# A change to a kernel

A Trainium2 kernel in Tile. Each change is traced through the code before it is run; then its result is given, and at the end why.

## The inputs

From the reference program:

~~~python
D_MODEL = 1024
BATCH = 1
SEQ = 512
DEPTH = 2
MIX_WIDTH = D_MODEL
CONV_A_WIDTH = MIX_WIDTH // 4
DIFF_WIDTH = MIX_WIDTH // 2
CONF_WIDTH = MIX_WIDTH - CONV_A_WIDTH - DIFF_WIDTH
N_DIFF_HEADS = 4
DIFF_HEAD_DIM = DIFF_WIDTH // (2 * N_DIFF_HEADS)
DIFF_V_DIM = 2 * DIFF_HEAD_DIM
SHORT_CONV_K = 3
CONF_CONV_K = 31
ROPE_THETA = 10000.0
Q_BLOCK = 128
FFN_HIDDEN = -(-8 * D_MODEL // (3 * 256)) * 256
RMS_EPS = 1e-6
LN_EPS = 1e-5
IN_SPLITS = [CONV_A_WIDTH, CONV_A_WIDTH, CONV_A_WIDTH,
             DIFF_WIDTH, DIFF_WIDTH, DIFF_WIDTH,
             2 * CONF_WIDTH]
IN_WIDTH = sum(IN_SPLITS)
DEPTH_2 = 1
CHUNK = 64
EPS = 1e-6
A_HEADS = 8
A_DK = 128
A_DV = 128
A_QK = A_HEADS * A_DK
A_VW = A_HEADS * A_DV
CONV_K = 4
A_CONV_CH = 2 * A_QK + A_VW
B_HEADS = 16
B_DH = 64
B_W = B_HEADS * B_DH
BAND_CHUNKS = 8
BAND_LEN = (BAND_CHUNKS + 1) * CHUNK
MAX_REL = 256
N_REL = (CHUNK - 1) + MAX_REL + 1
MEM_LEN = 256
M_HEADS = 4
M_DH = D_MODEL // M_HEADS
def setup_inputs(seed=0):
    out = dict(first_inputs(seed))
    for name, value in second_inputs(seed + 1).items():
        if name != "x":
            out[name + "_2"] = value
    return out
def setup_inputs(seed=0):
    import zlib
    import numpy as np
    out = dict(_drawn_inputs(seed))
    spreads = {}
    factors = {'glu_b': 4.56,
     'conf_ln_g': 4.948,
     'conf_ln_b': 4.841,
     'diff_subln_g': 3.403,
     'ffn_norm_g': 2.713,
     'norm_mix_2': 4.711,
     'head_norm_2': 8.0,
     'norm_xattn_2': 8.0,
     'norm_mem_2': 8.0,
     'norm_ffn_2': 15.004,
     'norm_final_2': 7.963}
    for name, (base, spread) in spreads.items():
        noise = np.random.default_rng([zlib.crc32(name.encode()), seed]).standard_normal(out[name].shape)
        drawn = base * np.exp(spread * noise) if base else spread * noise
        out[name] = __import__('jax').numpy.asarray(drawn.astype(out[name].dtype))
    for name, factor in factors.items():
        out[name] = (out[name] * factor).astype(out[name].dtype)
    return out
~~~

## The kernel

This version passes the check below. Parts that the changes do not touch are left out, as marked.

~~~python
import math
from contextlib import ExitStack
import numpy as np
import concourse.bass as bass
import concourse.tile as tile
from concourse import mybir
F32 = mybir.dt.float32
F32R = mybir.dt.float32r
I32 = mybir.dt.int32
AF = mybir.ActivationFunctionType
ALU = mybir.AluOpType
AX = mybir.AxisListType
PSUM = bass.MemoryType.PSUM
DRAM = bass.MemoryType.DRAM
MULT, ADD, SUB, MAX, MIN = ALU.mult, ALU.add, ALU.subtract, ALU.max, ALU.min
P = 128
S = 512
NT = 4
D = 1024
KT = 8
FF = 2816
NF = FF // P
NEG = -1e30
NSLOT = 8
NMID = 3
WBUF = 2
COLS = {}
def _col_layout():
    off = 0
    def add(name, n):
        nonlocal off
        COLS[name] = (off, n)
        off += n
    for l in range(2):
        add(f"mix_g{l}", 8)
        add(f"glu_b{l}", 4)
        add(f"dw_w{l}", 62)
        add(f"dw_b{l}", 2)
        add(f"ln_g{l}", 2)
        add(f"ln_b{l}", 2)
# ... lines 41 to 54 left out
    add("sgn", 1)
    COLS["_n"] = (off, 0)
_col_layout()
class Builder:
    def __init__(self, nc, tc, ctx, A):
        self.nc, self.tc, self.A = nc, tc, A
        ep = ctx.enter_context
        self.big = ep(tc.tile_pool(name="big", bufs=NSLOT))
        self.mp = ep(tc.tile_pool(name="mid", bufs=NMID))
        self.wp = ep(tc.tile_pool(name="wp", bufs=WBUF))
        self.cp = ep(tc.tile_pool(name="cp", bufs=1))
        self.tp = ep(tc.tile_pool(name="tp", bufs=6))
        self.sp = ep(tc.tile_pool(name="sp", bufs=4))
        self.pp = ep(tc.tile_pool(name="pp", bufs=1, space=PSUM))
        self.dp = ep(tc.tile_pool(name="dp", bufs=1, space=DRAM))
    def slot(self, name, dt=F32):
        return self.big.tile([P, 4096], dt, tag="S", name=name)
    def mid(self, name, dt=F32):
        return self.mp.tile([P, 2560], dt, tag="M", name=name)
    def t(self, name="t"):
        return self.tp.tile([P, S], F32, tag="t", name=name)
    def col(self, n, name, bufs=None):
        if bufs != 1:
            assert n <= 8
            return self.sp.tile([P, 8], F32, tag="c8", name=name, bufs=13)[:, :n]
        return self.sp.tile([P, n], F32, tag=name, name=name, bufs=1)
    def sq128(self, name):
        return self.sp.tile([P, P], F32, tag="q", name=name, bufs=5)
    def ps(self, tag, name="ps"):
        return self.pp.tile([P, S], F32, tag=tag, name=name, bufs={"pj": 3, "sc": 2, "tr": 2, "o": 1}[tag])
    def c(self, name, i=0, n=1, rows=P):
        off, _ = COLS[name]
        return self.cols[:rows, off + i:off + i + n]
    def tt(self, out, a, b, op, eng=None):
        (eng or self.nc.vector).tensor_tensor(out, a, b, op=op)
    def ts(self, out, a, s1, op0, s2=None, op1=None, eng=None):
        e = eng or self.nc.vector
        if op1 is None:
            e.tensor_scalar(out, a, s1, None, op0=op0)
        else:
            e.tensor_scalar(out, a, s1, s2, op0=op0, op1=op1)
    def stt(self, out, a, s, b, op0, op1):
        self.nc.vector.scalar_tensor_tensor(out, a, s, b, op0=op0, op1=op1)
    def act(self, out, a, f, **kw):
        self.nc.scalar.activation(out, a, f, **kw)
    def cpy(self, out, a, scale=None):
        if scale is None:
            self.nc.scalar.activation(out, a, AF.Copy)
        else:
            self.nc.scalar.activation(out, a, AF.Copy, scale=scale)
    def split(self, hi, lo, src, scale=None):
        if scale is None:
            self.cpy(hi, src)
            self.tt(lo, src, hi.bitcast(F32), SUB)
        else:
            self.cpy(hi, src, scale)
            self.stt(lo, src, scale, hi.bitcast(F32), MULT, SUB)
    def wload(self, src, n=1024):
        nc = self.nc
        raw = self.wp.tile([P, 1024], F32, tag="raw", name="raw")
        hi = self.wp.tile([P, 1024], F32R, tag="hi", name="hi")
        lo = self.wp.tile([P, 1024], F32R, tag="lo", name="lo")
        nc.sync.dma_start(raw[:, :n], src)
        self.split(hi[:, :n], lo[:, :n], raw[:, :n])
        return hi, lo
    def mm3(self, out, lh, ll, rh, rl, start, stop, **kw):
        mm = self.nc.tensor.matmul
        mm(out, lh, rh, start=start, stop=False, **kw)
        mm(out, lh, rl, start=False, stop=False, **kw)
        mm(out, ll, rh, start=False, stop=stop, **kw)
    def proj(self, src, xh, xl, n=S):
        hi, lo = self.wload(src)
        ps = self.ps("pj", "pj")
        for k in range(KT):
            w = slice(k * P, (k + 1) * P)
            self.mm3(ps[:, :n], hi[:, w], lo[:, w], xh[:, k, :n], xl[:, k, :n], k == 0, k == KT - 1)
        return ps
    def proj_tok(self, src, xh, xl, ntok=NT):
        pss = [self.ps("pj", "pv") for _ in range((ntok + 1) // 2)]
        for half in range(2):
            hi, lo = self.wload(src[:, half * 1024:(half + 1) * 1024])
            for kk in range(4):
                k = half * 4 + kk
                w = slice(kk * 256, (kk + 1) * 256)
                for t in range(ntok):
                    tk = slice(t * P, (t + 1) * P)
                    o = pss[t // 2][:, (t % 2) * 256:(t % 2) * 256 + 256]
                    self.mm3(o, xh[:, k, tk], xl[:, k, tk], hi[:, w], lo[:, w], k == 0 and t % 2 == 0, k == KT - 1 and t % 2 == 1, skip_group_check=True)
        return pss
    def consts(self):
        nc, A, cp = self.nc, self.A, self.cp
        self.ident = cp.tile([P, P], F32, name="ident")
        self.ones = cp.tile([P, P], F32, name="ones")
        self.gmask = cp.tile([P, P], F32, name="gmask")
        self.cols = cp.tile([P, COLS["_n"][0]], F32, name="cols")
        self.mhalf = cp.tile([P, 1], F32, name="mhalf")
        self.phalf = cp.tile([P, 1], F32, name="phalf")
        self.hpi = cp.tile([P, 1], F32, name="hpi")
        nc.scalar.dma_start(self.cols, A["cols"])
        nc.scalar.dma_start(self.ident, A["ident"])
        nc.scalar.dma_start(self.gmask, A["gmask"])
        nc.vector.memset(self.ones, 1.0)
        nc.vector.memset(self.mhalf, -0.5)
        nc.vector.memset(self.phalf, 0.5)
        nc.vector.memset(self.hpi, math.pi / 2)
    def identb(self, n=NT):
        return self.ident.unsqueeze(1).to_broadcast([P, n, P])
    def tri(self, t, n=NT):
        return t[:, :n * P].rearrange("p (t c) -> p t c", c=P)
    def powc(self, out, a, e):
        n = a.shape[-1]
        self.nc.gpsimd.tensor_tensor(out, a, e.to_broadcast([P, n]), op=ALU.pow)
    def diag_cols(self, ps, n=NT):
        tmp = self.t("dgx")
        self.tt(self.tri(tmp, n), self.tri(ps, n), self.identb(n), MULT)
        c = self.col(n, "dgc")
        self.nc.vector.tensor_reduce(c, self.tri(tmp, n), axis=AX.X, op=ADD)
        return c
    def bcast_cols(self, c, n=NT, name="rb"):
        dg = self.t("dg")
        self.tt(self.tri(dg, n), self.identb(n), c.unsqueeze(2).to_broadcast([P, n, P]), MULT)
        ps = self.ps("tr", "rbp")
        self.nc.tensor.matmul(ps[:, :n * P], self.ones, dg[:, :n * P], start=True, stop=True)
        rb = self.cp.tile([P, S], F32, tag="rb", name=name, bufs=2)
        self.cpy(rb[:, :n * P], ps[:, :n * P])
        return rb
    def colsum(self, sq, n=NT):
        ps = self.ps("tr", "css")
        self.nc.tensor.matmul(ps[:, :n * P], self.ones, sq[:, :n * P], start=True, stop=True)
        return self.diag_cols(ps, n)
    def rstd(self, c, dim, eps, name, n=NT):
        e = self.col(n, name + "e")
        self.ts(e, c, 1.0 / dim, MULT, eps, ADD)
        r = self.col(n, name)
        self.powc(r, e, self.mhalf)
        return r
    def prep(self, m, X, xh, xl, g, sq):
        x = X[:, m]
        self.split(xh[:, m], xl[:, m], x, g)
        if m == 0:
            self.act(sq, x, AF.Square)
        else:
            q = self.t("sqt")
            self.act(q, x, AF.Square)
            self.tt(sq, sq, q, ADD)
    def norm_bcast(self, sq, name="rb"):
        r = self.rstd(self.colsum(sq), D, 1e-6, "rs")
        return self.bcast_cols(r, name=name), r
    def new_x(self):
        xh = self.slot("xh", F32R).rearrange("p (k s) -> p k s", k=KT)
        xl = self.slot("xl", F32R).rearrange("p (k s) -> p k s", k=KT)
        return xh, xl
    def sqt(self):
        return self.cp.tile([P, S], F32, tag="sq", name="sq", bufs=1)
    def start(self):
        nc, A = self.nc, self.A
        X = self.slot("X").rearrange("p (k s) -> p k s", k=KT)
        for k in range(KT):
            nc.gpsimd.dma_start(X[:, k], A["xT"][:, k])
        self.X = X
        self.consts()
        xh, xl = self.new_x()
        sq = self.sqt()
        for m in range(KT):
            self.prep(m, X, xh, xl, self.c("mix_g0", m), sq)
        self.xh, self.xl = xh, xl
        self.rb, self.rcol = self.norm_bcast(sq)
    def rope_tables(self):
        nc, A = self.nc, self.A
        self.cs = self.dp.tile([2, P, S], F32, name="cs")
        pi = self.tp.tile([P, S], I32, tag="t", name="posi")
        nc.gpsimd.dma_start(pi, A["pos"][0:1, :].to_broadcast([P, S]))
        ang, k, r = self.t("ang"), self.t("kq"), self.t("rr")
        nc.vector.tensor_copy(ang, pi)
# ... lines 229 to 234 left out
        for i in range(4):
            if i < 3:
                e = math.floor(math.log2(rest)) - 7
                part = math.floor(rest / 2.0 ** e) * 2.0 ** e
            else:
                part = rest
            self.stt(r, k, -part, src, MULT, ADD)
            rest, src = rest - part, r
        lim = 3.1415925
# ... lines 244 to 246 left out
        self.ts(sn, sn, self.c("sgn"), MULT)
        self.stt(r, r, -1.0, r, MULT, MAX)
        self.act(cs, r, AF.Sin, bias=self.hpi, scale=-1.0)
        nc.gpsimd.dma_start(self.cs[0], cs)
        nc.gpsimd.dma_start(self.cs[1], sn)
    def lambdas(self):
        nc, A = self.nc, self.A
        lt = self.t("lamt")
        nc.gpsimd.dma_start(lt, A["lam"][0:1, :].to_broadcast([P, S]))
        self.nlam = []
        s = self.cp.tile([P, 4], F32, name="lams")
        tmp = self.t("lamp")
        for l in range(2):
            for i in range(2):
                b = l * 256 + i * 128
                nc.vector.tensor_tensor_reduce(out=tmp[:, 0:64], in0=lt[:, b:b + 64], in1=lt[:, b + 64:b + 128], scale=1.0,
                                               scalar=0.0, op0=MULT, op1=ADD, accum_out=s[:, 2 * l + i:2 * l + i + 1])
        self.act(s, s, AF.Exp)
        for l in range(2):
            li = 0.8 - 0.6 * math.exp(-0.3 * l)
            nl = self.cp.tile([P, 1], F32, name=f"nlam{l}")
# ... lines 268 to 270 left out
    def mix1(self, l):
        nc, A = self.nc, self.A
        xh, xl, rb = self.xh, self.xl, self.rb
        W = lambda u: A[f"w_in{l}"][u]
        aux = self.mid("aux")
        cosr, sinr = aux[:, 0:512], aux[:, 512:1024]
        caus = aux[:, 1024:1536]
        acc = [aux[:, 1536 + 512 * i:2048 + 512 * i] for i in range(2)]
        nc.scalar.dma_start(cosr, self.cs[0])
        nc.scalar.dma_start(sinr, self.cs[1])
        nc.scalar.dma_start(caus, A["caus"])
        vs = self.mid("vs")
        v = vs[:, 0:2048].rearrange("p (t e) -> p t e", t=NT)
        zc = [vs[:, 2048:2560], self.t("zc1")]
        yh, yl = self.new_x()
        hw = self.col(62, "hw", 1)
        self.ts(hw, self.c(f"dw_w{l}", 0, 62), 0.5, MULT)
        hb = self.col(2, "hb", 1)
        self.ts(hb, self.c(f"glu_b{l}", 2, 2), 0.5, MULT)
        gs = self.col(1, "gs", 1)
        self.ts(gs, self.c(f"sub_g{l}"), 0.2 + 0.6 * math.exp(-0.3 * l) if l else 0.8, MULT)
        assert abs((1.0 - (0.8 - 0.6 * math.exp(-0.3 * l))) - (0.2 + 0.6 * math.exp(-0.3 * l))) < 1e-12
        hlg = self.col(4, "hlg", 1)
        self.ts(hlg, self.cols[:, COLS[f"ln_g{l}"][0]:COLS[f"ln_g{l}"][0] + 4], 0.5, MULT)
        def conf_in(i):
            pv = self.proj(W(14 + i), xh, xl)
            pg = self.proj(W(16 + i), xh, xl)
            cv, cg = self.t("cv"), self.t("cg")
            self.tt(cv, pv, rb, MULT)
            self.ts(cv, cv, self.c(f"glu_b{l}", i), ADD)
            self.tt(cg, pg, rb, MULT)
            self.act(cg, cg, AF.Tanh, bias=hb[:, i:i + 1], scale=0.5)
            self.stt(zc[i], cg, 1.0, cv, ADD, MULT)
        def conf_conv(i):
            w = lambda d: hw[:, i * 31 + 30 - d:i * 31 + 31 - d]
            self.ts(acc[i], zc[i], w(0), MULT, self.c(f"dw_b{l}", i), ADD)
            for d in range(1, 31):
                self.stt(acc[i][:, d:], zc[i][:, :S - d], w(d), acc[i][:, d:], MULT, ADD)
        qk = {}
        def rope(pr, a, m, u):
            if pr not in qk:
                qk[pr] = self.slot("qk", F32R).rearrange("p (a h m s) -> p a h m s", a=2, h=2, m=2)
            dst = qk[pr][:, a]
            ps = self.proj(W(u), xh, xl)
            raw, sw = self.t("rraw"), self.t("rsw")
            self.cpy(raw, ps)
            for b in range(2):
                nc.gpsimd.dma_start(sw[64 * b:64 * b + 32], raw[64 * b + 32:64 * b + 64])
                nc.gpsimd.dma_start(sw[64 * b + 32:64 * b + 64], raw[64 * b:64 * b + 32])
            self.tt(raw, raw, cosr, MULT)
            self.tt(sw, sw, sinr, MULT)
            self.tt(raw, raw, sw, ADD)
            self.split(dst[:, 0, m], dst[:, 1, m], raw)
        def vproj(c):
            pss = self.proj_tok(A[f"w_v{l}"][c], xh, xl)
            for t in range(NT):
                self.cpy(v[:, t, c * 256:(c + 1) * 256], pss[t // 2][:, (t % 2) * 256:(t % 2) * 256 + 256],
                         self.rcol[:, t:t + 1])
        st = {}
        def scores(h, t):
            n = P * (t + 1)
            r0 = 64 * (h % 2)
            rows = slice(r0, r0 + 64)
            E, L = [], self.col(2, "L", 4)
            for m in range(2):
                w = qk[h // 2]
                ps = self.ps("sc", "sc")
                tk = slice(t * P, (t + 1) * P)
                self.mm3(ps[:, :n], w[rows, 0, 0, m, tk], w[rows, 0, 1, m, tk], w[rows, 1, 0, m, :n], w[rows, 1, 1, m, :n], True, True)
                e, nm = self.t("E"), self.col(1, "nm", 5)
                nc.vector.tensor_tensor_reduce(out=e[:, :n], in0=ps[:, :n], in1=caus[:, 384 - P * t:384 - P * t + n],
                                               scale=-0.125, scalar=1e30, op0=ADD, op1=MIN, accum_out=nm)
                self.act(e[:, :n], e[:, :n], AF.Exp, bias=nm, scale=-1.0, accum_out=L[:, m:m + 1])
                E.append(e)
            R = self.col(2, "R", 4)
            nc.vector.reciprocal(R, L)
            f = self.col(1, "f", 4)
            self.stt(f, L[:, 0:1], self.nlam[l], R[:, 1:2], MULT, MULT)
            self.stt(E[0][:, :n], E[1][:, :n], f, E[0][:, :n], MULT, ADD)
            st[h, t] = (E[0], R)
        def pv(h, t, o, ss, rl):
            a, R = st.pop((h, t))
            ps = self.ps("tr", "aTp")
            for kt in range(t + 1):
                nc.tensor.transpose(ps[:, kt * P:(kt + 1) * P], a[:, kt * P:(kt + 1) * P], self.ident)
            aT = self.t("aT")
            n = P * (t + 1)
            if t % 2:
                self.cpy(aT[:, :n], ps[:, :n])
            else:
                nc.vector.tensor_copy(aT[:, :n], ps[:, :n])
            oo = o[:, t * P:(t + 1) * P]
            for kt in range(t + 1):
                nc.tensor.matmul(oo, aT[:, kt * P:(kt + 1) * P], v[:, kt, h * P:(h + 1) * P], start=kt == 0, stop=kt == t)
            nc.vector.tensor_copy(rl[:, t:t + 1], R[:, 0:1])
            junk = self.sq128("junk")
            self.act(junk, oo, AF.Square, scale=R[:, 0:1], accum_out=ss[:, t:t + 1])
        def att(h):
            o = self.ps("o", "o")
            ss, rl = self.col(4, "ss", 2), self.col(4, "rl", 2)
            for t in range(NT):
                scores(h, t)
                pv(h, t, o, ss, rl)
            r = self.rstd(ss, P, 1e-6, "ors")
            self.tt(r, r, rl, MULT)
            on = self.t("on")
            self.tt(self.tri(on), self.tri(o), r.unsqueeze(2).to_broadcast([P, NT, P]), MULT)
            ps = self.ps("tr", "yTp")
            for t in range(NT):
                nc.tensor.transpose(ps[:, t * P:(t + 1) * P], on[:, t * P:(t + 1) * P], self.ident)
            self.split(yh[:, 2 + h], yl[:, 2 + h], ps, gs)
        def branch_a(i):
            pc = self.proj(W(2 + i), xh, xl)
            ac = self.t("ac")
            self.tt(ac, pc, rb, MULT)
            px = self.proj(W(4 + i), xh, xl)
            ax = self.t("ax")
            self.tt(ax, px, rb, MULT)
            self.tt(ac, ac, ax, MULT)
            cw = lambda k: self.c(f"sc_w{l}", i * 3 + k)
            cz = self.t("cz")
            self.ts(cz, ac, cw(2), MULT)
            for d in (1, 2):
                self.stt(cz[:, d:], ac[:, :S - d], cw(2 - d), cz[:, d:], MULT, ADD)
            pb = self.proj(W(i), xh, xl)
            ab = self.t("ab")
            self.tt(ab, pb, rb, MULT)
            self.tt(cz, cz, ab, MULT)
            self.split(yh[:, i], yl[:, i], cz)
        def conf_ln():
            ps = self.ps("tr", "mup")
            for i in range(2):
                nc.tensor.matmul(ps, self.ones, acc[i], start=i == 0, stop=i == 1)
            q = []
            for i in range(2):
                self.stt(acc[i], ps, -1.0 / 256, acc[i], MULT, ADD)
                s = self.t("lnq")
                self.act(s, acc[i], AF.Square)
                q.append(s)
            self.tt(q[0], q[0], q[1], ADD)
            r = self.rstd(self.colsum(q[0]), 256, 1e-5, "lrs")
            rl = self.bcast_cols(r, name="lnb")
            for i in range(2):
                self.tt(acc[i], acc[i], rl, MULT)
                th, vv = self.t("lth"), self.t("lv")
                self.act(th, acc[i], AF.Tanh, bias=hlg[:, 2 + i:3 + i], scale=hlg[:, i:i + 1])
                self.act(vv, acc[i], AF.Identity, bias=self.c(f"ln_b{l}", i), scale=self.c(f"ln_g{l}", i))
                self.stt(vv, th, 1.0, vv, ADD, MULT)
                self.split(yh[:, 6 + i], yl[:, 6 + i], vv, 0.5)
        conf_in(0)
        conf_in(1)
        self.tt(cosr, cosr, rb, MULT)
        self.tt(sinr, sinr, rb, MULT)
        rope(0, 0, 0, 6)
        rope(0, 1, 0, 10)
        rope(0, 0, 1, 8)
        rope(0, 1, 1, 12)
        vproj(0)
        att(0)
        att(1)
        conf_conv(0)
        rope(1, 0, 0, 7)
        rope(1, 1, 0, 11)
        rope(1, 0, 1, 9)
        rope(1, 1, 1, 13)
        vproj(1)
        att(2)
        att(3)
        conf_conv(1)
        branch_a(0)
        branch_a(1)
        conf_ln()
        xh2, xl2 = self.new_x()
        sq = self.sqt()
        for m in range(KT):
            hi, lo = self.wload(A[f"w_out{l}"][m])
            ps = self.ps("pj", "pj")
            order = [0, 1, 6, 7, 2, 3, 4, 5]
            for i, k in enumerate(order):
                w = slice(k * P, (k + 1) * P)
                self.mm3(ps, hi[:, w], lo[:, w], yh[:, k], yl[:, k], i == 0, i == KT - 1)
            self.tt(self.X[:, m], self.X[:, m], ps, ADD)
            self.prep(m, self.X, xh2, xl2, self.c(f"ffn_g{l}", m), sq)
        self.xh, self.xl = xh2, xl2
        self.rb, self.rcol = self.norm_bcast(sq)
    def ffn(self, wg, wu, wd, evac, mid=None):
        xh, xl, rb = self.xh, self.xl, self.rb
        sl = [self.slot("act", F32R).rearrange("p (k s) -> p k s", k=KT) for _ in range(5)]
        sl.append(self.mid("act", F32R)[:, :2048].rearrange("p (k s) -> p k s", k=4))
        hl = [(sl[i // 8][:, i % 8], sl[(i + 1) // 8][:, (i + 1) % 8]) for i in range(0, 2 * NF, 2)]
        for f in range(NF):
            pg = self.proj(wg[f], xh, xl)
            g, th, u = self.t("g"), self.t("th"), self.t("u")
            self.tt(g, pg, rb, MULT)
            self.act(th, g, AF.Tanh, scale=0.5)
            self.stt(g, th, 1.0, g, ADD, MULT)
            pu = self.proj(wu[f], xh, xl)
            self.stt(u, pu, 0.5, rb, MULT, MULT)
            self.tt(u, u, g, MULT)
            self.split(*hl[f], u)
        if mid is not None:
            mid()
        for m in range(KT):
            ps = self.ps("pj", "pj")
            for c in range(3):
                nk = min(8, NF - 8 * c)
                hi, lo = self.wload(wd[m][:, c * 1024:c * 1024 + nk * P], nk * P)
                for k in range(nk):
                    w = slice(k * P, (k + 1) * P)
                    self.mm3(ps, hi[:, w], lo[:, w], *hl[8 * c + k], c + k == 0, c == 2 and k == nk - 1)
            evac(m, ps)
    def block1(self):
        A = self.A
        self.mix1(0)
        xh2, xl2 = self.new_x()
        sq = self.sqt()
        def evac(m, ps):
            self.tt(self.X[:, m], self.X[:, m], ps, ADD)
            self.prep(m, self.X, xh2, xl2, self.c("mix_g1", m), sq)
        self.ffn(A["w_gate0"], A["w_up0"], A["w_down0"], evac)
        self.xh, self.xl = xh2, xl2
        self.rb, self.rcol = self.norm_bcast(sq)
        self.mix1(1)
    def mem_prep(self):
        nc, A = self.nc, self.A
        mh = [self.mid("memh", F32R)[:, :2048].rearrange("p (k s) -> p k s", k=KT) for _ in range(2)]
        kp = lambda t: t.rearrange("p (k s) -> p k s", k=2)
        sq = self.t("msq")
        for i in range(4):
            x, q = self.t("mx"), self.t("mx2")
            nc.scalar.dma_start(kp(x), A["memT"][:, 2 * i:2 * i + 2])
            dst = q if i else sq
            self.act(dst, x, AF.Square)
            if i:
                self.tt(sq, sq, q, ADD)
        self.tt(sq[:, :256], sq[:, :256], sq[:, 256:], ADD)
        r = self.rstd(self.colsum(sq, 2), D, 1e-6, "mrs", 2)
        rb = self.bcast_cols(r, 2, name="mrb")
        for i in range(4):
            x = self.t("mx")
            nc.scalar.dma_start(kp(x), A["memT"][:, 2 * i:2 * i + 2])
            for j in range(2):
                k, y = 2 * i + j, x[:, 256 * j:256 * j + 256]
                self.stt(y, y, self.c("mem_g", k), rb[:, :256], MULT, MULT)
                self.split(mh[0][:, k], mh[1][:, k], y)
        self.memh = mh
    def mem_kv(self):
        nc, A = self.nc, self.A
        mh, ml = self.memh
        kv = self.slot("kv")
        k = kv[:, :2048].rearrange("p (j s) -> p j s", j=8)
        v = kv[:, 2048:].rearrange("p (t e) -> p t e", t=2)
        for u in range(8):
            ps = self.proj(A["w_mk"][u], mh, ml, 256)
            self.cpy(k[:, u], ps[:, :256])
        for c in range(4):
            ps = self.proj_tok(A["w_mv"][c], mh, ml, 2)[0]
            for t in range(2):
                self.cpy(v[:, t, c * 256:(c + 1) * 256], ps[:, t * 256:t * 256 + 256])
        self.kvd = self.dp.tile([P, 4096], F32, name="kvd")
        nc.gpsimd.dma_start(self.kvd, kv)
    def boundary(self, sq, sqg):
        nc = self.nc
        X = self.X
        rf = self.rstd(self.colsum(sq), D, 1e-6, "rf")
        c2 = self.colsum(sqg)
        e = self.col(4, "e2")
        self.tt(e, c2, rf, MULT)
        self.tt(e, e, rf, MULT)
        r2 = self.rstd(e, D, 1e-6, "r2")
        self.tt(r2, r2, rf, MULT)
        rbt = self.bcast_cols(r2, name="rbt")
        rbf = self.bcast_cols(rf, name="rbf")
        gg = self.col(8, "gg", 1)
        self.tt(gg, self.c("fin_g", 0, 8), self.c("mix2_g", 0, 8), MULT)
        xh, xl = self.new_x()
        for m in range(KT):
            h = self.t("h")
            self.stt(h, X[:, m], gg[:, m:m + 1], rbt, MULT, MULT)
            self.split(xh[:, m], xl[:, m], h)
        for m in range(KT):
            self.stt(X[:, m], X[:, m], self.c("fin_g", m), rbf, MULT, MULT)
        self.xd = self.dp.tile([P, KT, S], F32, name="xd")
        nc.gpsimd.dma_start(self.xd, X)
        self.xh, self.xl = xh, xl
    def gdn(self):
        nc, A = self.nc, self.A
        xh, xl = self.xh, self.xl
        mm = nc.tensor.matmul
        H = 8
        hcv = self.cp.tile([P, 96], F32, name="hcv")
        self.ts(hcv, self.c("conv2", 0, 96), 0.5, MULT)
        hnh = self.col(1, "hnh", 1)
        self.ts(hnh, self.c("hn"), 0.5, MULT)
        hi, lo = self.wload(A["w_ab"], 512)
        ps = self.ps("pj", "pj")
        for k in range(KT):
            w = slice(k * 64, (k + 1) * 64)
            self.mm3(ps[0:64], hi[:, w], lo[:, w], xh[:, k], xl[:, k], k == 0, k == KT - 1)
        al, na, e, z, z2 = [self.t(n)[0:8] for n in ("al", "na", "ae", "az", "az2")]
        self.ts(al, ps[0:8], self.c("dtb", rows=8), ADD)
        self.stt(na, al, -1.0, al, MULT, MIN)
        self.act(e, na, AF.Exp)
        self.ts(z, e, 2.0, ADD)
# ... lines 575 to 578 left out
        for d in (13, 11, 9, 7, 5, 3):
            self.stt(e, e, 1.0 / d, z2, ADD, MULT)
        self.stt(z, e, 1.0, z, ADD, MULT)
        self.ts(al, al, 0.0, MAX)
        self.stt(z, z, 2.0, al, MULT, ADD)
        nea = self.col(1, "nea", 1)
        self.act(nea[0:8], self.c("alog", rows=8), AF.Exp)
        self.ts(z, z, nea[0:8], MULT, -1.0, MULT)
        rows = self.slot("rows")
        rm = rows[0:8, 2048:2560]
        nc.scalar.dma_start(rm, A["rmask"])
        ra, rbt = rows[:, 0:512], rows[0:32, 512:1024]
        nc.gpsimd.memset(ra, 0.0)
        nc.gpsimd.memset(rbt, 0.0)
        G = ra[0:8]
        nc.vector.tensor_tensor_scan(G, rm, z, 0.0, op0=MULT, op1=ADD)
        vw = lambda a: a.rearrange("p (t f c) -> p t f c", t=4, f=2)
        Gv = vw(G)
        L1, L2 = Gv[:, :, 0, 63:64], Gv[:, :, 1, 63:64]
        b64 = lambda a: a.to_broadcast([8, 4, 64])
        Gf, rem, fe = ra[32:40], ra[64:72], ra[96:104]
        g2 = rows[0:8, 1024:1536]
        r2 = rows[0:8, 1536:2048]
        nc.vector.tensor_copy(vw(g2)[:, :, 0], Gv[:, :, 0])
        self.tt(vw(g2)[:, :, 1], Gv[:, :, 1], b64(L1), ADD)
        self.stt(vw(r2)[:, :, 0], Gv[:, :, 0], -1.0, b64(L1), MULT, ADD)
        self.ts(vw(r2)[:, :, 1], Gv[:, :, 1], -1.0, MULT)
        nc.vector.tensor_copy(Gf, g2)
        nc.vector.tensor_copy(rem, r2)
        fw = rows[0:8, 2560:3072]
        for f in range(2):
            self.tt(vw(fw)[:, :, f], vw(r2)[:, :, f], b64(L2), ADD)
        nc.vector.tensor_copy(fe, fw)
        nc.vector.tensor_copy(rbt[0:8], ps[32:40])
        gl = self.col(4, "gl", 1)
        self.tt(gl[0:8].unsqueeze(2), L1, L2, ADD)
        self.act(gl[0:8], gl[0:8], AF.Exp)
        gd = self.dp.tile([8, 2, S], F32, name="gd")
        gld = self.dp.tile([8, 4], F32, name="gld")
        nc.gpsimd.dma_start(gd[:, 0], G)
        nc.gpsimd.dma_start(gd[:, 1], g2)
        nc.gpsimd.dma_start(gld, gl[0:8])
        egl = self.cp.tile([P, 32], F32, name="egl")
        nc.gpsimd.dma_start(egl, gld.rearrange("h t -> (h t)").unsqueeze(0).to_broadcast([P, 32]))
        pA = self.ps("tr", "pA")
        for t in range(NT):
            nc.tensor.transpose(pA[:, t * P:(t + 1) * P], ra[:, t * P:(t + 1) * P], self.ident)
        pA = self.tri(pA)
        cst = self.cp.tile([P, 5, 4, 8], F32, name="cst")
# ... lines 628 to 633 left out
        pB = self.ps("tr", "pB")
# ... lines 635 to 638 left out
        self.act(ebc, ebc, AF.Exp, scale=-1.0)
        def conv(u, ch, dst):
            ps = self.proj(A["w_gd"][u], xh, xl)
            raw, acc = self.t("craw"), self.t("cacc")
            self.cpy(raw, ps)
            w = lambda d: hcv[:, ch * 4 + 3 - d:ch * 4 + 4 - d]
            self.cpy(acc, ps, w(0))
            for d in range(1, 4):
                self.stt(acc[:, d:], raw[:, :S - d], w(d), acc[:, d:], MULT, ADD)
            self.act(raw, acc, AF.Tanh)
            self.stt(dst, raw, 1.0, acc, ADD, MULT)
        kT = self.slot("kT").rearrange("p (h s) -> p h s", h=H)
        Dm = self.slot("Dm").rearrange("p (b c) -> p b c", b=32)
        C = self.slot("C").rearrange("p (b c) -> p b c", b=32)
        nk = self.cp.tile([P, H, 4], F32, name="nk")
        fc = self.cp.tile([P, H, 4], F32, name="fc")
# ... lines 655 to 674 left out
            pk = self.ps("sc", "kk")
# ... lines 676 to 679 left out
        dC = self.dp.tile([32, 4, 32, 32], F32, name="dC")
        dX = self.dp.tile([32, 4, 32, 32], F32, name="dX")
# ... lines 682 to 699 left out
        XL = inv[0:64, 0:1024].rearrange("p (b m) -> p b m", m=32)
        Y = self.slot("Y").rearrange("p (b c) -> p b c", b=32)
# ... lines 702 to 707 left out
            pa, pn = self.ps("sc", "pa"), self.t("pn")
# ... lines 709 to 714 left out
            p2 = self.ps("sc", "p2")
# ... lines 716 to 726 left out
            pa, pn = self.ps("sc", "pa"), self.t("pn")
# ... lines 728 to 735 left out
            p2 = self.ps("sc", "p2")
# ... lines 737 to 753 left out
        for h in range(H):
# ... lines 755 to 758 left out
            pv = self.ps("tr", "vtp")
# ... lines 760 to 763 left out
            pk = self.ps("tr", "ktp")
# ... lines 765 to 780 left out
            pq = self.ps("sc", "qk")
# ... lines 782 to 788 left out
            for t in range(NT):
                tk = slice(t * P, (t + 1) * P)
                R = vn[:, tk]
                if t:
                    pks = self.ps("tr", "kS")
                    mm(pks[:, :P], kT[:, h, tk], St, start=True, stop=True)
                    R = self.sq128("Rg")
                    self.stt(R, pks[:, :P], neg[:, t, h:h + 1], vn[:, tk], MULT, ADD)
                pu = self.ps("tr", "U")
                mm(pu[:, :P], Y[:, 4 * h + t], R, start=True, stop=True)
                U = self.sq128("U")
# ... lines 800 to 806 left out
                    pS = self.ps("tr", "Sn")
# ... lines 808 to 818 left out
            po = self.ps("tr", "oTp")
# ... lines 820 to 825 left out
    def band(self):
        nc, A = self.nc, self.A
        xh, xl = self.xh, self.xl
# ... lines 829 to 837 left out
        for pr in range(8):
# ... lines 839 to 843 left out
            for h in (2 * pr, 2 * pr + 1):
                r0 = 64 * (h % 2)
                rw = slice(r0, r0 + 64)
                B = self.t("B")
                nc.scalar.dma_start(B, A["relx"][h])
                nc.gpsimd.memset(B[0:64, 448:512], NEG)
                PT = self.mid("PT", F32R)
# ... lines 851 to 855 left out
                    ps = self.ps("sc", "sc")
# ... lines 857 to 864 left out
                    pt = self.ps("tr", "PTp")
# ... lines 866 to 880 left out
    def merge(self):
        nc, A = self.nc, self.A
        xh, xl = self.xh, self.xl
# ... lines 884 to 898 left out
        X = self.slot("X").rearrange("p (k s) -> p k s", k=KT)
# ... lines 900 to 907 left out
        self.xh, self.xl = xh2, xl2
# ... lines 909 to 911 left out
    def xattn(self):
        nc, A = self.nc, self.A
        xh, xl, X = self.xh, self.xl, self.X
# ... lines 915 to 922 left out
        vv = [a[:, 2048:].rearrange("p (t e) -> p t e", t=2) for a in (kvh, kvl)]
        oh, ol = self.new_x()
        for h in range(4):
# ... lines 926 to 929 left out
            PT = self.mid("xPT", F32R)[:, :2048].rearrange("p (a k s) -> p a k s", a=2, k=2)
            for t in range(NT):
                tk = slice(t * P, (t + 1) * P)
                ps = self.ps("sc", "xs")
# ... lines 934 to 944 left out
                pt = self.ps("tr", "xPTp")
# ... lines 946 to 960 left out
        self.xh, self.xl = xh2, xl2
        self.rb, self.rcol = self.norm_bcast(sq)
    def ffn_last1(self):
        A = self.A
        sq, sqg = self.sqt(), self.t("sqg")
        def evac(m, ps):
            x = self.X[:, m]
            self.tt(x, x, ps, ADD)
            for dst, sc in ((sq, None), (sqg, self.c("fin_g", m))):
                q = dst if m == 0 else self.t("sqt")
                if sc is None:
                    self.act(q, x, AF.Square)
                else:
                    self.act(q, x, AF.Square, scale=sc)
                if m:
                    self.tt(dst, dst, q, ADD)
# ... lines 977 to 983 left out
        def evac(m, ps):
            x = X[:, m]
            self.tt(x, x, ps, ADD)
            q = sq if m == 0 else self.t("sqt")
            self.act(q, x, AF.Square)
            if m:
                self.tt(sq, sq, q, ADD)
        self.ffn(A["w_gate2"], A["w_up2"], A["w_down2"], evac)
        rb, _ = self.norm_bcast(sq)
# ... lines 993 to 995 left out
    def build(self):
        self.start()
        self.rope_tables()
        self.lambdas()
        self.block1()
        self.ffn_last1()
        self.gdn()
        self.band()
        self.merge()
        self.xattn()
        self.ffn_last2()
def _emit(nc, tc, A):
    with ExitStack() as ctx:
        b = Builder(nc, tc, ctx, A)
        b.build()
def _pk(w, cols=P):
    k, n = w.shape
    return np.ascontiguousarray(
        w.reshape(k // P, P, n // cols, cols).transpose(2, 1, 0, 3).reshape(n // cols, P, (k // P) * cols))
def _pc(v):
    return np.ascontiguousarray(v.reshape(-1, P).T)
def _rows(v):
    o = np.zeros((P, 1), np.float32)
    o[:v.shape[0], 0] = v
    return o
def _layout(i):
    f = {k: np.asarray(v) for k, v in i.items()}
    A = {}
    tr = lambda a: np.ascontiguousarray(a.T.reshape(-1, P, a.shape[0]).transpose(1, 0, 2))
# ... lines 1025 to 1028 left out
    def put(name, a):
        off, n = COLS[name]
        assert a.shape == (P, n), (name, a.shape)
        cols[:, off:off + n] = a
# ... lines 1033 to 1061 left out
    put("invf", np.tile(inv, 4)[:, None])
# ... lines 1063 to 1075 left out
    ab = np.zeros((D, 64), np.float32)
# ... lines 1077 to 1091 left out
    rb = f["rel_bias_2"][:, ::-1]
# ... lines 1093 to 1095 left out
def kernel(**inputs):
# ... lines 1097 to 1100 left out
    A = {k: nc.dram_tensor("in_" + k, a.shape, mybir.dt.from_np(a.dtype), kind="ExternalInput").ap()
         for k, a in arrays.items()}
    A["outT"] = nc.dram_tensor("outT", (P, KT, S), F32, kind="ExternalOutput").ap()
# ... lines 1104 to 1109 left out
~~~

## The check

Each version is built for the chip and then run in the instruction-level simulator with its race detector on. The run must end, and the outputs must be finite and agree with the reference within bounds. A version can fail by a data race, a semaphore race, a deadlock, NaN or inf, wrong values, a read of memory that it has not written, or a refusal by the build. The simulator fills memory that was never written with NaN and refuses most reads of bytes that still belong to an earlier tile. Tile gives a tile its slot at its first write; tiles of one tag take their slots in the order in which the code first writes them, while other ready work may be reordered; a deadlock over slots is found when the kernel is built.

## Change 1, to the kernel above

~~~diff
--- before.py
+++ after.py
@@ -1,3 +1,4 @@
+import heapq
 import math
 from contextlib import ExitStack
 import numpy as np
@@ -67,6 +68,27 @@
         self.sp = ep(tc.tile_pool(name="sp", bufs=4))
         self.pp = ep(tc.tile_pool(name="pp", bufs=1, space=PSUM))
         self.dp = ep(tc.tile_pool(name="dp", bufs=1, space=DRAM))
+        self.heap, self.now, self.seq = [], 0.0, 0
+    def later(self, k, fn):
+        heapq.heappush(self.heap, (self.now + k, self.seq, fn))
+        self.seq += 1
+    def tick(self, dt=1.0):
+        end = self.now + dt
+        while self.heap and self.heap[0][0] <= end:
+            self.now, _, fn = heapq.heappop(self.heap)
+            fn()
+        self.now = end
+    def flush(self):
+        while self.heap:
+            self.now, _, fn = heapq.heappop(self.heap)
+            fn()
+    def ring(self, tile_, n):
+        state = [0]
+        def nxt(name=None):
+            i = state[0]
+            state[0] = (i + 1) % n
+            return tile_[:, 512 * i:512 * i + 512]
+        return nxt
     def slot(self, name, dt=F32):
         return self.big.tile([P, 4096], dt, tag="S", name=name)
     def mid(self, name, dt=F32):
@@ -128,6 +150,8 @@
         for k in range(KT):
             w = slice(k * P, (k + 1) * P)
             self.mm3(ps[:, :n], hi[:, w], lo[:, w], xh[:, k, :n], xl[:, k, :n], k == 0, k == KT - 1)
+            if k in (2, 5, 7):
+                self.tick(n / S)
         return ps
     def proj_tok(self, src, xh, xl, ntok=NT):
         pss = [self.ps("pj", "pv") for _ in range((ntok + 1) // 2)]
@@ -139,7 +163,9 @@
                 for t in range(ntok):
                     tk = slice(t * P, (t + 1) * P)
                     o = pss[t // 2][:, (t % 2) * 256:(t % 2) * 256 + 256]
-                    self.mm3(o, xh[:, k, tk], xl[:, k, tk], hi[:, w], lo[:, w], k == 0 and t % 2 == 0, k == KT - 1 and t % 2 == 1, skip_group_check=True)
+                    self.mm3(o, xh[:, k, tk], xl[:, k, tk], hi[:, w], lo[:, w], k == 0 and t % 2 == 0, k == KT - 1 and t % 2 == 1,
+                             skip_group_check=True)
+                self.tick(0.75 * ntok / NT)
         return pss
     def consts(self):
         nc, A, cp = self.nc, self.A, self.cp
@@ -292,35 +318,41 @@
         assert abs((1.0 - (0.8 - 0.6 * math.exp(-0.3 * l))) - (0.2 + 0.6 * math.exp(-0.3 * l))) < 1e-12
         hlg = self.col(4, "hlg", 1)
         self.ts(hlg, self.cols[:, COLS[f"ln_g{l}"][0]:COLS[f"ln_g{l}"][0] + 4], 0.5, MULT)
+        er = self.ring(self.slot("er"), 8)
+        rr = self.ring(self.mid("rr"), 5)
         def conf_in(i):
             pv = self.proj(W(14 + i), xh, xl)
+            cv, cg = rr(), rr()
+            self.tt(cv, pv, rb, MULT)
+            self.act(cv, cv, AF.Identity, bias=self.c(f"glu_b{l}", i))
             pg = self.proj(W(16 + i), xh, xl)
-            cv, cg = self.t("cv"), self.t("cg")
-            self.tt(cv, pv, rb, MULT)
-            self.ts(cv, cv, self.c(f"glu_b{l}", i), ADD)
             self.tt(cg, pg, rb, MULT)
             self.act(cg, cg, AF.Tanh, bias=hb[:, i:i + 1], scale=0.5)
             self.stt(zc[i], cg, 1.0, cv, ADD, MULT)
-        def conf_conv(i):
+        def conf_conv(i, d0, d1):
             w = lambda d: hw[:, i * 31 + 30 - d:i * 31 + 31 - d]
-            self.ts(acc[i], zc[i], w(0), MULT, self.c(f"dw_b{l}", i), ADD)
-            for d in range(1, 31):
-                self.stt(acc[i][:, d:], zc[i][:, :S - d], w(d), acc[i][:, d:], MULT, ADD)
+            for d in range(d0, min(d1, 31)):
+                if d == 0:
+                    self.ts(acc[i], zc[i], w(0), MULT, self.c(f"dw_b{l}", i), ADD)
+                else:
+                    self.stt(acc[i][:, d:], zc[i][:, :S - d], w(d), acc[i][:, d:], MULT, ADD)
         qk = {}
         def rope(pr, a, m, u):
             if pr not in qk:
                 qk[pr] = self.slot("qk", F32R).rearrange("p (a h m s) -> p a h m s", a=2, h=2, m=2)
             dst = qk[pr][:, a]
             ps = self.proj(W(u), xh, xl)
-            raw, sw = self.t("rraw"), self.t("rsw")
+            raw, sw = rr(), rr()
             self.cpy(raw, ps)
             for b in range(2):
                 nc.gpsimd.dma_start(sw[64 * b:64 * b + 32], raw[64 * b + 32:64 * b + 64])
                 nc.gpsimd.dma_start(sw[64 * b + 32:64 * b + 64], raw[64 * b:64 * b + 32])
-            self.tt(raw, raw, cosr, MULT)
-            self.tt(sw, sw, sinr, MULT)
-            self.tt(raw, raw, sw, ADD)
-            self.split(dst[:, 0, m], dst[:, 1, m], raw)
+            def fin():
+                self.tt(raw, raw, cosr, MULT)
+                self.tt(sw, sw, sinr, MULT)
+                self.tt(raw, raw, sw, ADD)
+                self.split(dst[:, 0, m], dst[:, 1, m], raw)
+            self.later(2.2, fin)
         def vproj(c):
             pss = self.proj_tok(A[f"w_v{l}"][c], xh, xl)
             for t in range(NT):
@@ -331,94 +363,119 @@
             n = P * (t + 1)
             r0 = 64 * (h % 2)
             rows = slice(r0, r0 + 64)
-            E, L = [], self.col(2, "L", 4)
+            E, L = [], self.col(2, "L")
+            w = qk[h // 2]
+            tk = slice(t * P, (t + 1) * P)
             for m in range(2):
-                w = qk[h // 2]
                 ps = self.ps("sc", "sc")
-                tk = slice(t * P, (t + 1) * P)
-                self.mm3(ps[:, :n], w[rows, 0, 0, m, tk], w[rows, 0, 1, m, tk], w[rows, 1, 0, m, :n], w[rows, 1, 1, m, :n], True, True)
-                e, nm = self.t("E"), self.col(1, "nm", 5)
+                self.mm3(ps[:, :n], w[rows, 0, 0, m, tk], w[rows, 0, 1, m, tk], w[rows, 1, 0, m, :n], w[rows, 1, 1, m, :n],
+                         True, True)
+                e, nm = er(), self.col(1, "nm")
                 nc.vector.tensor_tensor_reduce(out=e[:, :n], in0=ps[:, :n], in1=caus[:, 384 - P * t:384 - P * t + n],
                                                scale=-0.125, scalar=1e30, op0=ADD, op1=MIN, accum_out=nm)
                 self.act(e[:, :n], e[:, :n], AF.Exp, bias=nm, scale=-1.0, accum_out=L[:, m:m + 1])
                 E.append(e)
-            R = self.col(2, "R", 4)
+            R = self.col(2, "R")
             nc.vector.reciprocal(R, L)
-            f = self.col(1, "f", 4)
+            f = self.col(1, "f")
             self.stt(f, L[:, 0:1], self.nlam[l], R[:, 1:2], MULT, MULT)
             self.stt(E[0][:, :n], E[1][:, :n], f, E[0][:, :n], MULT, ADD)
-            st[h, t] = (E[0], R)
-        def pv(h, t, o, ss, rl):
-            a, R = st.pop((h, t))
+            if t == 0:
+                st[h] = (self.col(4, "ss"), self.col(4, "rl"))
+            nc.vector.tensor_copy(st[h][1][:, t:t + 1], R[:, 0:1])
+            st[h, t] = E[0]
+        def pv(h, t):
+            a = st.pop((h, t))
+            ss, rl = st[h]
+            if t == 0:
+                st[h, "o"] = self.ps("o", "o")
+            o = st[h, "o"]
             ps = self.ps("tr", "aTp")
             for kt in range(t + 1):
                 nc.tensor.transpose(ps[:, kt * P:(kt + 1) * P], a[:, kt * P:(kt + 1) * P], self.ident)
             aT = self.t("aT")
             n = P * (t + 1)
-            if t % 2:
-                self.cpy(aT[:, :n], ps[:, :n])
-            else:
-                nc.vector.tensor_copy(aT[:, :n], ps[:, :n])
-            oo = o[:, t * P:(t + 1) * P]
-            for kt in range(t + 1):
-                nc.tensor.matmul(oo, aT[:, kt * P:(kt + 1) * P], v[:, kt, h * P:(h + 1) * P], start=kt == 0, stop=kt == t)
-            nc.vector.tensor_copy(rl[:, t:t + 1], R[:, 0:1])
-            junk = self.sq128("junk")
-            self.act(junk, oo, AF.Square, scale=R[:, 0:1], accum_out=ss[:, t:t + 1])
-        def att(h):
-            o = self.ps("o", "o")
-            ss, rl = self.col(4, "ss", 2), self.col(4, "rl", 2)
-            for t in range(NT):
-                scores(h, t)
-                pv(h, t, o, ss, rl)
+            self.cpy(aT[:, :n], ps[:, :n])
+            def mul():
+                oo = o[:, t * P:(t + 1) * P]
+                for kt in range(t + 1):
+                    nc.tensor.matmul(oo, aT[:, kt * P:(kt + 1) * P], v[:, kt, h * P:(h + 1) * P], start=kt == 0,
+                                     stop=kt == t)
+                junk = self.sq128("junk")
+                self.act(junk, oo, AF.Square, scale=rl[:, t:t + 1], accum_out=ss[:, t:t + 1])
+            return mul
+        def fin1(h):
+            ss, rl = st[h]
             r = self.rstd(ss, P, 1e-6, "ors")
             self.tt(r, r, rl, MULT)
             on = self.t("on")
-            self.tt(self.tri(on), self.tri(o), r.unsqueeze(2).to_broadcast([P, NT, P]), MULT)
+            self.tt(self.tri(on), self.tri(st.pop((h, "o"))), r.unsqueeze(2).to_broadcast([P, NT, P]), MULT)
+            st[h, "on"] = on
+        def fin2(h):
+            on = st.pop((h, "on"))
             ps = self.ps("tr", "yTp")
             for t in range(NT):
                 nc.tensor.transpose(ps[:, t * P:(t + 1) * P], on[:, t * P:(t + 1) * P], self.ident)
             self.split(yh[:, 2 + h], yl[:, 2 + h], ps, gs)
+        def att(heads, start, dt):
+            i = start
+            for h in heads:
+                for t in range(NT):
+                    self.later(i, lambda h=h, t=t: scores(h, t))
+                    def tr(h=h, t=t):
+                        self.later(0.8, pv(h, t))
+                    self.later(i + 2.1 * dt, tr)
+                    i += dt
+                self.later(i + 2.8 * dt + 0.9, lambda h=h: fin1(h))
+                self.later(i + 4 * dt + 1.2, lambda h=h: fin2(h))
         def branch_a(i):
             pc = self.proj(W(2 + i), xh, xl)
-            ac = self.t("ac")
+            ac = rr()
             self.tt(ac, pc, rb, MULT)
             px = self.proj(W(4 + i), xh, xl)
-            ax = self.t("ax")
+            ax, cz = rr(), rr()
             self.tt(ax, px, rb, MULT)
-            self.tt(ac, ac, ax, MULT)
+            self.tt(ac, ac, ax, MULT, eng=nc.gpsimd)
+            pb = self.proj(W(i), xh, xl)
             cw = lambda k: self.c(f"sc_w{l}", i * 3 + k)
-            cz = self.t("cz")
             self.ts(cz, ac, cw(2), MULT)
             for d in (1, 2):
                 self.stt(cz[:, d:], ac[:, :S - d], cw(2 - d), cz[:, d:], MULT, ADD)
-            pb = self.proj(W(i), xh, xl)
-            ab = self.t("ab")
-            self.tt(ab, pb, rb, MULT)
-            self.tt(cz, cz, ab, MULT)
+            self.tt(ax, pb, rb, MULT)
+            self.tt(cz, cz, ax, MULT)
             self.split(yh[:, i], yl[:, i], cz)
-        def conf_ln():
+        def ln1():
             ps = self.ps("tr", "mup")
             for i in range(2):
                 nc.tensor.matmul(ps, self.ones, acc[i], start=i == 0, stop=i == 1)
             q = []
             for i in range(2):
                 self.stt(acc[i], ps, -1.0 / 256, acc[i], MULT, ADD)
-                s = self.t("lnq")
+                s = er()
                 self.act(s, acc[i], AF.Square)
                 q.append(s)
             self.tt(q[0], q[0], q[1], ADD)
-            r = self.rstd(self.colsum(q[0]), 256, 1e-5, "lrs")
-            rl = self.bcast_cols(r, name="lnb")
+            st["lnq"] = q[0]
+        def ln2():
+            st["lnc"] = self.rstd(self.colsum(st["lnq"]), 256, 1e-5, "lrs")
+        def ln3():
+            rl = self.bcast_cols(st["lnc"], name="lnb")
             for i in range(2):
                 self.tt(acc[i], acc[i], rl, MULT)
-                th, vv = self.t("lth"), self.t("lv")
+                th, vv = er(), er()
                 self.act(th, acc[i], AF.Tanh, bias=hlg[:, 2 + i:3 + i], scale=hlg[:, i:i + 1])
                 self.act(vv, acc[i], AF.Identity, bias=self.c(f"ln_b{l}", i), scale=self.c(f"ln_g{l}", i))
                 self.stt(vv, th, 1.0, vv, ADD, MULT)
                 self.split(yh[:, 6 + i], yl[:, 6 + i], vv, 0.5)
         conf_in(0)
+        for i in range(11):
+            self.later(1 + 2 * i, lambda i=i: conf_conv(0, 3 * i, 3 * i + 3))
         conf_in(1)
+        for i in range(11):
+            self.later(17 + 2 * i, lambda i=i: conf_conv(1, 3 * i, 3 * i + 3))
+        self.later(41, ln1)
+        self.later(43, ln2)
+        self.later(45, ln3)
         self.tt(cosr, cosr, rb, MULT)
         self.tt(sinr, sinr, rb, MULT)
         rope(0, 0, 0, 6)
@@ -426,20 +483,16 @@
         rope(0, 0, 1, 8)
         rope(0, 1, 1, 12)
         vproj(0)
-        att(0)
-        att(1)
-        conf_conv(0)
+        att((0, 1), 0.1, 2.0)
         rope(1, 0, 0, 7)
         rope(1, 1, 0, 11)
         rope(1, 0, 1, 9)
         rope(1, 1, 1, 13)
         vproj(1)
-        att(2)
-        att(3)
-        conf_conv(1)
+        att((2, 3), 0.1, 1.9)
         branch_a(0)
         branch_a(1)
-        conf_ln()
+        self.flush()
         xh2, xl2 = self.new_x()
         sq = self.sqt()
         for m in range(KT):
~~~

### Trace

1. Hunks in order.
 - Imports and `__init__`: `heapq`, a heap, `now`, `seq`; `later`, `tick`, `flush`, and `ring`, which cuts a tile into 512-column pieces handed out cyclically.
 - `proj`: three ticks of `n / S`. `proj_tok`: one tick of 0.75 per `kk`, eight in all.
 - `mix1` setup: `er`, 8 pieces of a new "S" slot; `rr`, 5 pieces of a new "M" tile.
 - `conf_in`, `rope`, `branch_a`: "t" tiles become `rr` pieces; the rope tail is deferred by 2.2; one multiply goes to GpSimd.
 - `conf_conv`: split into runs of three taps.
 - `scores`, `pv`, `mul`, `fin1`, `fin2`: attention split into callbacks; `ss` and `rl` are made per head in `scores`; `o` is made in `pv` at t == 0 (tag "o", one PSUM bank).
 - `att`: posts the callbacks at computed times. `ln1`, `ln2`, `ln3`: posted at 41, 43, 45. `flush` runs before `new_x`.

2. Is the time base exact? `tick` pops in time order and sets `now` to the event's time, so a nested `later(0.8, …)` counts from that event. Ties break on `seq`, so functions are never compared. A `proj` advances 3, `vproj` advances 8 × 0.75 = 6. Calling the end of `conf_in(1)` time 0: four ropes reach 12, `vproj(0)` reaches 18, the next four ropes 30, `vproj(1)` 36, and the six projections of `branch_a` 54.

3. Slots. "S": X, xh, xl, yh, yl, er, qk0, qk1 make 8 = NSLOT. `xh2` and `xl2` are first written after the flush, when xh, xl and the qk tiles have no later use. "M": aux, vs, rr make 3 = NMID. No pool grows. Both counts close.

4. Rope and conf. `raw, sw` take two of five pieces. `fin` runs 2.2 later, inside the following projection, while the next rope takes its pieces only after its own three ticks. The last rope of each pair has its `fin` run inside `vproj`, before `att` posts any scores. `conf_conv(0, …)` starts 1 after `zc[0]` is written, and the last `conf_conv(1, …)` is at 37, before `ln1` at 41. These are closed by program order, which Tile's dependency tracking keeps.

5. Operands. `self.tt(ac, ac, ax, MULT, eng=nc.gpsimd)` has SBUF operands only; the Trainium skill's PSUM page bars GpSimd only from PSUM. `bias=self.c(f"glu_b{l}", i)` on the Identity activation is a per-partition column, which ScalarE takes. In `branch_a`, `ax` is overwritten by `pb * rb` after the GpSimd multiply has read it; this is a tracked write-after-read on one tile. Legal.

6. PSUM tag "o" has one buffer. Does head h finish with `o` before head h+1 writes its own? Times relative to the `att` call with start 0.1, dt 2.0:
 - head 0 scores: 0.1, 2.1, 4.1, 6.1. Its last `tr` is at 6.1 + 4.2 = 10.3, and its last `mul` at 11.1.
 - after the inner loop, i = 8.1. `self.later(i + 2.8 * dt + 0.9, … fin1(h))` gives 8.1 + 5.6 + 0.9 = 14.6.
 - head 1, t = 0: scores 8.1, `tr` 12.3, `mul` 13.1.
 So `mul(1, 0)` at 13.1 is emitted before `fin1(0)` at 14.6. It first-writes o(1), while o(0) is still to be read by `self.tri(st.pop((h, "o")))` in `fin1(0)`. The values are keyed per head, so no name is confused; the question is slots.

7. Does that alone close a cycle? The matmul of `mul(1, 0)` needs o(0) released, so it needs `fin1(0)`. `fin1(0)` needs ss(0) and rl(0), complete since 11.1, and reads no later PE result. Other ready work may be reordered, so `fin1(0)` could go ahead of the waiting matmul, unless one of its own tiles is held back.

8. `fin1(0)` first calls `self.rstd(ss, P, 1e-6, "ors")`, which makes `e` and `r` by `self.col(...)` with `bufs` None. Both therefore carry tag "c8". Which "c8" first writes come earlier in the code? ss(1) is created in `scores(1, 0)`, but its first write is `accum_out=ss[:, t:t + 1]` in the junk activation of `mul(1, 0)`, emitted at 13.1. `scores(1, 3)` at 14.1 also first-writes L, nm, R and f there. First writes of one tag keep code order, so `e` at 14.6 must follow ss(1).
 The cycle is: matmul of `mul(1, 0)` waits for release of o(0); that release waits for the `on` multiply in `fin1(0)`; the multiply needs `r`, which needs `e`; `e` takes its "c8" slot only after ss(1) is first written; ss(1) is written by the activation that reads the output of `mul(1, 0)`.

9. Can anything break it? The 13 "c8" buffers do not matter, since order rather than count holds `e` back. `rl` is first written in `scores` by `tensor_copy`, but `ss` has no earlier write such as a memset. Tag "o" has `"o": 1`. Nothing breaks the cycle. The second call, with dt 1.9, repeats it: `mul(3, 0)` at 7.7 + 3.99 + 0.8 = 12.49, `fin1(2)` at 7.7 + 5.32 + 0.9 = 13.92.

10. Across calls: `fin1(1)` falls at 16.1 + 6.5 = 22.6 after the first call, and `mul(2, 0)` at 18 + 0.1 + 3.99 + 0.8 = 22.89. That pair is in order, so the fault lies between the two heads of one call.

11. The `er` ring has 8 pieces. In the second call scores fall at 36.1 + 1.9j, each `tr` 3.99 later. For j = 3: scores at 41.8 take pieces p and p+1; scores at 43.7 take p+2 and p+3; `ln3` at 45 takes four, p+4 to p+7; scores at 45.6 take p again. `tr` for j = 3 is at 45.79 and transposes `a`, which is E[0] in piece p, already overwritten. j = 4 meets the same at 47.5 against 47.69. These accesses are ordered, within one tile, so no race and no stale-tile refusal arises; the attention values would be wrong. This is a second, independent fault that would show only if the kernel ran.

12. Weighing. The ring overrun of step 11 gives finite wrong values on every schedule, but only at run time. The cycle of steps 6 to 9 holds on every schedule that keeps the first-write order of a tag, and is found when the kernel is built, so it is met first. The forecast is a deadlock over the "o" and "c8" slots, with wrong values as the fallback if the builder escaped it.

Verdict before the run: it deadlocks (chance of passing: 3 in 100).

### Result

The version deadlocked.

~~~text
DeadlockException: Deadlock detected!
Tile gs_4437 (needed by I-4438, InstTensorScalarPtr from kernel.py::115) is waiting for a slot of tag 'gs' (without tag= or offset=, a tile's tag is its name) of pool 'sp' (bufs=1); all of that tag's slots are held by gs_209.
Tile hlg_4439 (needed by I-4440, InstTensorScalarPtr from kernel.py::115) is waiting for a slot of tag 'hlg' (without tag= or offset=, a tile's tag is its name) of pool 'sp' (bufs=1); all of that tag's slots are held by hlg_211.
Tile o_1054 (needed by I-1074, InstMatmult from kernel.py::402) is waiting for a slot of tag 'o' (without tag= or offset=, a tile's tag is its name) of pool 'pp' (bufs=1); all of that tag's slots are held by o_797.
Tile sc_1242 (needed by I-1243, InstMatmult from kernel.py::144) is waiting for a slot of tag 'sc' (without tag= or offset=, a tile's tag is its name) of pool 'pp' (bufs=2); all of that tag's slots are held by sc_1090, sc_1097.
Tile hi_1853 (needed by I-1856, InstActivation from kernel.py::124) is waiting for a slot of tag 'hi' (without tag= or offset=, a tile's tag is its name) of pool 'wp' (bufs=2); all of that tag's slots are held by hi_1781, hi_1816.
Tile raw_1926 (needed by I-1929, InstDMACopy from kernel.py::139) is waiting for a slot of tag 'raw' (without tag= or offset=, a tile's tag is its name) of pool 'wp' (bufs=2); all of that tag's slots are held by raw_1852, raw_1889.
If the tiles on a line above must be live at the same time, raise bufs= for their tag or give some of them another tag.
  line 1157, in kernel: with tile.TileContext(nc) as tc:
~~~

## Trying a fix

Steps 6 to 9 found it: `o_1054`, waiting at line 402 with `bufs=1`, fits o(1) in `mul(1, 0)`, and holder `o_797` fits o(0), which awaits `fin1(0)`. `fin1` must precede the next head's first `mul`. Step 11's overrun is mended too: `ln3` must leave the `er` ring.

~~~diff
--- before.py
+++ after.py
@@ -427,5 +427,5 @@
                     self.later(i + 2.1 * dt, tr)
                     i += dt
-                self.later(i + 2.8 * dt + 0.9, lambda h=h: fin1(h))
+                self.later(i + 1.8 * dt + 0.9, lambda h=h: fin1(h))
                 self.later(i + 4 * dt + 1.2, lambda h=h: fin2(h))
         def branch_a(i):
@@ -463,5 +463,5 @@
             for i in range(2):
                 self.tt(acc[i], acc[i], rl, MULT)
-                th, vv = er(), er()
+                th, vv = self.t("lth"), self.t("lv")
                 self.act(th, acc[i], AF.Tanh, bias=hlg[:, 2 + i:3 + i], scale=hlg[:, i:i + 1])
                 self.act(vv, acc[i], AF.Identity, bias=self.c(f"ln_b{l}", i), scale=self.c(f"ln_g{l}", i))
~~~

`fin1(0)` moves to 12.6, between 11.1 and 13.1; with dt 1.9, `fin1(2)` falls at 12.02, between 10.59 and 12.49. Without `ln3`, `er` pieces are reused at least three score steps later, 5.7 against 3.99. `on` lives longer and `ln3` takes "t" tiles again, but the count stays within six. Both known faults close; a fault in left-out code or a misjudged slot total remains possible. Chance of passing: 83 in 100.

The patched version passed the check.

The pass confirms that moving `fin1` removes the slot deadlock; the patched version was not run on a chip. The ring hunk had no run of its own, so it is not proven. It returns `th` and `vv` to "t" tiles, giving up that small part of the change; `ln1` stays in the ring. "`fin1` must precede" is too strong: the cycle also needed the "c8" order. The patch cures the fault for the check.

## Why change 1 failed

The deciding rule is stated with the check: tiles of one tag are first written in the order in which the code writes them, so free buffers of "c8" did not help. Before the change, `att(h)` was emitted straight through: it read `o` to the end before the next head wrote its own, and took the norm's columns before that head's `ss`.

On a chip. The build stops while the instructions are being ordered, so no program exists and nothing reaches a chip.

The trace in hindsight. Step 8 decided it, on top of the times in step 6. The "c8" link was not named by the message, but the pass after `fin1` was moved agrees with it. Step 11 has one loose phrase that is false as it stands, "in piece p, already overwritten": the overwriting scores(3, 1) at 45.6 writes `e[:, :n]` with n = 256, so columns 0:256 of the 512 that are transposed. Its ring conflict stands on the printed times, but was never run, since the build stopped. In the patched version `ln1` still takes two pieces and `ln3` none, so a piece of a scores call returns after three or four such calls, 5.7 or more later against 3.99 for the transpose.

To carry over. When per-head work is turned into timed callbacks, compare the time of the last read of each single-buffered tile with the time of the next first write under its tag. Then check whether the freeing step's own tiles share a tag with tiles that come earlier in the code and are first written by the blocked step or by anything that waits for it. For a ring cut from one tile, count every taker between a piece's write and its last read, since no slot rule guards the pieces.
